# One-level Strassen–Winograd gate/up projection in the feed-forward block, with two-sided SBUF pools and the residual parked in DRAM

A Trainium2 kernel in Tile, reviewed for correctness before it was run.

## The reference

~~~python
import math
import jax, jax.numpy as jnp
from jax import lax
import numpy as np
D_MODEL = 2048
BATCH = 1
SEQ = 256
DEPTH = 1
HEAD_DIM = 128
H_A = 4
H_B = 6
H_C = 6
N_HEADS = H_A + H_B + H_C
H_SOFT = H_B + H_C
MIX_WIDTH = N_HEADS * HEAD_DIM
N_BRANCH = 3
D_FF = -(-(8 * D_MODEL) // (3 * 256)) * 256
Q_BLOCK = 128
MOBA_BLOCK = 256
MOBA_TOPK = 3
MOBA_Q_CHUNK = 32
DILATIONS = ((128, 1), (512, 4), (2048, 16))
BAND_BLOCK = 128
N_BUCKETS = 32
MAX_DISTANCE = 2048
RMS_EPS = 1e-6
NEG_INF = -1e30
kernel_name = 'hybrid_sb_moba_dilated_block'
def rmsnorm(x, g):
    xf = x.astype(jnp.float32)
    y = xf * lax.rsqrt(jnp.mean(xf * xf, axis=-1, keepdims=True) + RMS_EPS)
    return (y * g.astype(jnp.float32)).astype(x.dtype)
def t5_bucket(dist):
    max_exact = N_BUCKETS // 2
    d = jnp.maximum(dist, 0)
    df = jnp.maximum(d, 1).astype(jnp.float32)
    large = max_exact + (jnp.log(df / max_exact) / math.log(MAX_DISTANCE / max_exact)
                         * (N_BUCKETS - max_exact)).astype(jnp.int32)
    large = jnp.minimum(large, N_BUCKETS - 1)
    return jnp.where(d < max_exact, d, large)
def stick_breaking_attention(q, k, v):
    B, H, S, hd = q.shape
    scale = hd ** -0.5
    kpos = jnp.arange(S)
    def block(i):
        t0 = i * Q_BLOCK
        qb = lax.dynamic_slice_in_dim(q, t0, Q_BLOCK, axis=2)
        z = jnp.einsum('bhqd,bhkd->bhqk', qb, k).astype(jnp.float32) * scale
        qpos = t0 + jnp.arange(Q_BLOCK)
        past = kpos[None, :] < qpos[:, None]
        log_beta = jax.nn.log_sigmoid(z)
        log_1mb = jnp.where(past, jax.nn.log_sigmoid(-z), 0.0)
        after = lax.cumsum(log_1mb, axis=3, reverse=True) - log_1mb
        w = jnp.where(past, jnp.exp(log_beta + after), 0.0)
        return jnp.einsum('bhqk,bhkd->bhqd', w.astype(v.dtype), v)
    out = lax.map(block, jnp.arange(S // Q_BLOCK))
    return jnp.moveaxis(out, 0, 2).reshape(B, H, S, hd)
def moba_attention(q, k, v, bias_table):
    B, H, S, hd = q.shape
    nb = -(-S // MOBA_BLOCK)
    s_pad = nb * MOBA_BLOCK
    pad = ((0, 0), (0, 0), (0, s_pad - S), (0, 0))
    kp, vp = jnp.pad(k, pad), jnp.pad(v, pad)
    kblk = kp.reshape(B, H, nb, MOBA_BLOCK, hd)
    vblk = vp.reshape(B, H, nb, MOBA_BLOCK, hd)
    scale = hd ** -0.5
    bias_hb = bias_table.T.astype(jnp.float32)
    n_sel = min(MOBA_TOPK, nb - 1)
    own_blk = jnp.arange(S) // MOBA_BLOCK
    if n_sel > 0:
        kmean = jnp.mean(kblk, axis=3)
        gate = jnp.einsum('bhsd,bhnd->bhsn', q, kmean).astype(jnp.float32)
        fully_past = jnp.arange(nb)[None, :] < own_blk[:, None]
        gate = jnp.where(fully_past, gate, NEG_INF)
        _, sel = lax.top_k(gate, n_sel)
        sel_ok = sel < own_blk[:, None]
    b_idx = jnp.arange(B)[:, None, None, None]
    h_idx = jnp.arange(H)[None, :, None, None]
    in_blk = jnp.arange(MOBA_BLOCK)
    def chunk(i):
        t0 = i * MOBA_Q_CHUNK
        qc = lax.dynamic_slice_in_dim(q, t0, MOBA_Q_CHUNK, axis=2)
        tq = t0 + jnp.arange(MOBA_Q_CHUNK)
        b0 = (t0 // MOBA_BLOCK) * MOBA_BLOCK
        k_own = lax.dynamic_slice_in_dim(kp, b0, MOBA_BLOCK, axis=2)
        v_own = lax.dynamic_slice_in_dim(vp, b0, MOBA_BLOCK, axis=2)
        dist = tq[:, None] - (b0 + in_blk)[None, :]
        l_own = jnp.einsum('bhqd,bhkd->bhqk', qc, k_own).astype(jnp.float32) * scale
        l_own = jnp.where(dist >= 0, l_own + bias_hb[:, t5_bucket(dist)], NEG_INF)
        if n_sel == 0:
            p = jax.nn.softmax(l_own, axis=-1).astype(v.dtype)
            return jnp.einsum('bhqk,bhkd->bhqd', p, v_own)
        sc = lax.dynamic_slice_in_dim(sel, t0, MOBA_Q_CHUNK, axis=2)
        ok = lax.dynamic_slice_in_dim(sel_ok, t0, MOBA_Q_CHUNK, axis=2)
        k_sel = kblk[b_idx, h_idx, sc]
        v_sel = vblk[b_idx, h_idx, sc]
        dist_sel = tq[:, None, None] - (sc[..., None] * MOBA_BLOCK + in_blk)
        l_sel = jnp.einsum('bhqd,bhqnkd->bhqnk', qc, k_sel).astype(jnp.float32) * scale
        l_sel = l_sel + bias_hb[h_idx[..., None], t5_bucket(dist_sel)]
        n_past = n_sel * MOBA_BLOCK
        l_sel = jnp.where(ok[..., None], l_sel, NEG_INF).reshape(B, H, MOBA_Q_CHUNK, n_past)
        p = jax.nn.softmax(jnp.concatenate([l_sel, l_own], axis=-1), axis=-1).astype(v.dtype)
        o = jnp.einsum('bhqk,bhqkd->bhqd', p[..., :n_past],
                       v_sel.reshape(B, H, MOBA_Q_CHUNK, n_past, hd))
        return o + jnp.einsum('bhqk,bhkd->bhqd', p[..., n_past:], v_own)
    out = lax.map(chunk, jnp.arange(S // MOBA_Q_CHUNK))
    return jnp.moveaxis(out, 0, 2).reshape(B, H, S, hd)
def dilated_attention(q, k, v, bias_table):
    B, H, S, hd = q.shape
    scale = hd ** -0.5
    bb = BAND_BLOCK
    qi = jnp.arange(bb)[:, None]
    kj = jnp.arange(2 * bb)[None, :]
    delta = qi + bb - kj
    outs, lses = [], []
    for window, r in DILATIONS:
        span = window // r
        L = S // r
        nb = -(-L // bb)
        Lp = nb * bb
        def to_sub(t):
            t = t.reshape(B, H, L, r, hd).swapaxes(2, 3)
            return jnp.pad(t, ((0, 0), (0, 0), (0, 0), (0, Lp - L), (0, 0)))
        def band(t):
            t = jnp.pad(to_sub(t), ((0, 0), (0, 0), (0, 0), (bb, 0), (0, 0))).reshape(B, H, r, nb + 1, bb, hd)
            return jnp.concatenate([t[:, :, :, :-1], t[:, :, :, 1:]], axis=4)
        qs = to_sub(q).reshape(B, H, r, nb, bb, hd)
        kb, vb = band(k), band(v)
        key_idx = (jnp.arange(nb)[:, None, None] - 1) * bb + kj[None]
        mask = (delta >= 0) & (delta <= span) & (key_idx >= 0)
        bias = jnp.transpose(bias_table[t5_bucket(delta * r)], (2, 0, 1)).astype(jnp.float32)
        logits = jnp.einsum('bhrnqd,bhrnkd->bhrnqk', qs, kb).astype(jnp.float32) * scale
        logits = jnp.where(mask, logits + bias[:, None, None], NEG_INF)
        m = jnp.max(logits, axis=-1, keepdims=True)
        p = jnp.exp(logits - m)
        den = jnp.sum(p, axis=-1, keepdims=True)
        o = jnp.einsum('bhrnqk,bhrnkd->bhrnqd', (p / den).astype(v.dtype), vb)
        lse = (m + jnp.log(den))[..., 0]
        def from_sub(t):
            t = t.reshape((B, H, r, Lp) + t.shape[5:])[:, :, :, :L]
            return jnp.swapaxes(t, 2, 3).reshape((B, H, S) + t.shape[4:])
        outs.append(from_sub(o))
        lses.append(from_sub(lse))
    w = jax.nn.softmax(jnp.stack(lses, axis=0), axis=0)
    return jnp.einsum('gbhs,gbhsd->bhsd', w.astype(v.dtype), jnp.stack(outs, axis=0))
def hybrid_layer(x, g_mix, w_in, q_gain, k_gain, w_branch, w_out, g_ffn, w_gu, w_down, rel_bias):
    B, S, _ = x.shape
    h = rmsnorm(x, g_mix)
    proj = h @ w_in
    qkv = proj[..., :3 * MIX_WIDTH].reshape(B, S, 3, N_HEADS, HEAD_DIM)
    qkv = jnp.transpose(qkv, (2, 0, 3, 1, 4))
    q, k, v = qkv[0], qkv[1], qkv[2]
    gates = jax.nn.sigmoid(proj[..., 3 * MIX_WIDTH:].astype(jnp.float32)).astype(x.dtype)
    gates = gates.reshape(B, S, N_BRANCH, D_MODEL)
    o_a = stick_breaking_attention(q[:, :H_A], k[:, :H_A], v[:, :H_A])
    qn = rmsnorm(q[:, H_A:], q_gain[:, None, :])
    kn = rmsnorm(k[:, H_A:], k_gain[:, None, :])
    o_b = moba_attention(qn[:, :H_B], kn[:, :H_B], v[:, H_A:H_A + H_B], rel_bias[:, :H_B])
    o_c = dilated_attention(qn[:, H_B:], kn[:, H_B:], v[:, H_A + H_B:], rel_bias[:, H_B:])
    def flat(o):
        return jnp.transpose(o, (0, 2, 1, 3)).reshape(B, S, -1)
    ea, eb = H_A * HEAD_DIM, (H_A + H_B) * HEAD_DIM
    merged = (gates[:, :, 0] * (flat(o_a) @ w_branch[:ea])
              + gates[:, :, 1] * (flat(o_b) @ w_branch[ea:eb])
              + gates[:, :, 2] * (flat(o_c) @ w_branch[eb:]))
    x = x + merged @ w_out
    h2 = rmsnorm(x, g_ffn)
    gu = h2 @ w_gu
    x = x + (jax.nn.silu(gu[..., :D_FF]) * gu[..., D_FF:]) @ w_down
    return x
def setup_inputs(seed: int = 0) -> dict:
    key = jax.random.key(seed)
    ks = jax.random.split(key, 11)
    def nrm(k, shape, s):
        return jax.random.normal(k, shape, jnp.float32) * s
    return {
        'x': nrm(ks[0], (BATCH, SEQ, D_MODEL), 1.0),
        'g_mix': 1.0 + nrm(ks[1], (DEPTH, D_MODEL), 0.02),
        'w_in': nrm(ks[2], (DEPTH, D_MODEL, 3 * MIX_WIDTH + N_BRANCH * D_MODEL), D_MODEL ** -0.5),
        'q_gain': 1.0 + nrm(ks[3], (DEPTH, H_SOFT, HEAD_DIM), 0.02),
        'k_gain': 1.0 + nrm(ks[4], (DEPTH, H_SOFT, HEAD_DIM), 0.02),
        'w_branch': nrm(ks[5], (DEPTH, MIX_WIDTH, D_MODEL), (MIX_WIDTH / N_BRANCH) ** -0.5),
        'w_out': nrm(ks[6], (DEPTH, D_MODEL, D_MODEL), D_MODEL ** -0.5),
        'g_ffn': 1.0 + nrm(ks[7], (DEPTH, D_MODEL), 0.02),
        'w_gu': nrm(ks[8], (DEPTH, D_MODEL, 2 * D_FF), D_MODEL ** -0.5),
        'w_down': nrm(ks[9], (DEPTH, D_FF, D_MODEL), D_FF ** -0.5),
        'rel_bias': nrm(ks[10], (N_BUCKETS, H_SOFT), 0.5),
    }
def reference(x, g_mix, w_in, q_gain, k_gain, w_branch, w_out, g_ffn, w_gu, w_down, rel_bias):
    for l in range(DEPTH):
        x = hybrid_layer(x, g_mix[l], w_in[l], q_gain[l], k_gain[l], w_branch[l], w_out[l],
                         g_ffn[l], w_gu[l], w_down[l], rel_bias)
    return x
_drawn_inputs = setup_inputs
def setup_inputs(seed=0):
    import zlib
    import numpy as np
    out = dict(_drawn_inputs(seed))
    spreads = {}
    factors = {'g_mix': 5.4, 'q_gain': 8.0, 'k_gain': 8.0, 'g_ffn': 4.011}
    for name, (base, spread) in spreads.items():
        noise = np.random.default_rng([zlib.crc32(name.encode()), seed]).standard_normal(out[name].shape)
        drawn = base * np.exp(spread * noise) if base else spread * noise
        out[name] = __import__('jax').numpy.asarray(drawn.astype(out[name].dtype))
    for name, factor in factors.items():
        out[name] = (out[name] * factor).astype(out[name].dtype)
    return out
~~~

## The kernel before

This version passed the check below.

~~~python
from contextlib import ExitStack
import numpy as np
import concourse.bass as bass
import concourse.tile as tile
from concourse import mybir
from concourse._compat import with_exitstack
from concourse.masks import make_identity
F32 = mybir.dt.float32
F32R = mybir.dt.float32r
AF = mybir.ActivationFunctionType
ALU = mybir.AluOpType
AX = mybir.AxisListType
PSUM = bass.MemoryType.PSUM
DRAM = bass.MemoryType.DRAM
P = 128
D = 2048
S = 256
NT = S // P
KT = D // P
HD = 128
H_A, H_B, H_C = 4, 6, 6
NH = H_A + H_B + H_C
H_SOFT = H_B + H_C
D_FF = 5632
NF = D_FF // P
NB = 512
EPS = 1e-6
SCALE = HD ** -0.5
N_BUCKETS = 32
MAX_DISTANCE = 2048
NEG = -1e30
NDIST = 3 * P - 1
def distance_tables():
    d = 2 * P - 1 - np.arange(NDIST)
    exact = N_BUCKETS // 2
    df = np.maximum(d, 1).astype(np.float32)
    large = exact + (
        np.log(df / np.float32(exact)) / np.float32(np.log(MAX_DISTANCE / exact)) * np.float32(N_BUCKETS - exact)
    ).astype(np.int32)
    bucket = np.where(d < exact, np.maximum(d, 0), np.minimum(large, N_BUCKETS - 1))
    onehot = ((bucket[None, :] == np.arange(N_BUCKETS)[:, None]) & (d >= 0)[None, :]).astype(np.float32)
    count = (d <= P).astype(np.int64) + (d % 4 == 0) + (d % 16 == 0)
    causal = np.where(d >= 0, 0.0, NEG)
    dilated = np.where((d >= 0) & (count > 0), np.log(np.maximum(count, 1)), NEG)
    extra = np.concatenate([np.tile(causal, (H_B, 1)), np.tile(dilated, (H_C, 1))])
    return onehot, extra.astype(np.float32)
@with_exitstack
def hybrid_block(ctx: ExitStack, tc: tile.TileContext, x, g_mix, w_in, q_gain, k_gain, w_branch, w_out,
                 g_ffn, w_gu, w_down, rel_bias, onehot, extra, out):
    nc = tc.nc
    x, out = x[0], out[0]
    w_in, w_branch, w_out, w_gu, w_down = (w[0] for w in (w_in, w_branch, w_out, w_gu, w_down))
    consts = ctx.enter_context(tc.tile_pool(name="consts", bufs=1))
    wpool = ctx.enter_context(tc.tile_pool(name="wpool", bufs=3))
    small = ctx.enter_context(tc.tile_pool(name="small", bufs=2))
    acc = ctx.enter_context(tc.tile_pool(name="acc", bufs=4, space=PSUM))
    tr = ctx.enter_context(tc.tile_pool(name="tr", bufs=2, space=PSUM))
    att = ctx.enter_context(tc.tile_pool(name="att", bufs=1, space=PSUM))
    dram = ctx.enter_context(tc.tile_pool(name="dram", bufs=1, space=DRAM))
    gmix = consts.tile([KT, P], F32, name="gmix")
    nc.scalar.dma_start(gmix, g_mix[0].rearrange("(k p) -> k p", p=P))
    nc.scalar.preload_act_table_set("natural_log_exp_and_others")
    ident = consts.tile([P, P], F32, name="ident")
    make_identity(nc, ident)
    def split(hi, lo, src):
        nc.scalar.copy(hi, src)
        nc.vector.tensor_sub(lo, src, hi.bitcast(F32))
    def weights(w, row0, nk, col0, fine):
        for c in range(0, nk, 2):
            raw = wpool.tile([P, 2, NB], F32, name="w_raw", bufs=5)
            hi = wpool.tile([P, 2, NB], F32R, name="w_hi")
            lo = wpool.tile([P, 2, NB], F32R, name="w_lo")
            src = w[row0 + c * P: row0 + (c + 2) * P, col0: col0 + NB].rearrange("(k p) n -> p k n", p=P)
            if fine and c < 4:
                for k in range(2):
                    nc.sync.dma_start(raw[:, k, :], src[:, k, :])
                    split(hi[:, k, :], lo[:, k, :], raw[:, k, :])
                    yield c + k, hi[:, k, :], lo[:, k, :]
                continue
            nc.sync.dma_start(raw, src)
            split(hi, lo, raw)
            for k in range(2):
                yield c + k, hi[:, k, :], lo[:, k, :]
    stages, slow_stages = [], []
    def advance(queue):
        while queue:
            try:
                next(queue[0])
                return
            except StopIteration:
                queue.pop(0)
    def finish_stages(queue):
        while queue:
            advance(queue)
    def project(a_hi, a_lo, k0, w, row0, nk, col0, fine=False, last=1):
        ps = [acc.tile([P, NB], F32, name="ps") for _ in range(NT)]
        held = []
        for k, w_hi, w_lo in weights(w, row0, nk, col0, fine):
            if k % 2 == 0 and k:
                advance(stages)
                advance(slow_stages)
            held.append((k, w_hi, w_lo))
            if k < nk - last or k == nk - 1:
                for t in range(NT):
                    for kk, hi, lo in held:
                        ah = a_hi[:, k0 + kk, t * P:(t + 1) * P]
                        al = a_lo[:, k0 + kk, t * P:(t + 1) * P]
                        nc.tensor.matmul(ps[t], ah, hi, start=kk == 0, stop=False)
                        nc.tensor.matmul(ps[t], ah, lo, start=False, stop=False)
                        nc.tensor.matmul(ps[t], al, hi, start=False, stop=kk == nk - 1)
                held = []
        return ps
    def rsqrt_mean(dst, ss, n, cols):
        v = small.tile([P, cols], F32, name=f"rs_v{cols}")
        nc.vector.tensor_scalar(v, ss, 1.0 / n, EPS, op0=ALU.mult, op1=ALU.add)
        y = small.tile([P, cols], F32, name=f"rs_y{cols}")
        nc.scalar.activation(y, v, AF.Ln)
        nc.scalar.activation(y, y, AF.Exp, scale=-0.5)
        t = small.tile([P, cols], F32, name=f"rs_t{cols}")
        for it in range(2):
            nc.vector.tensor_mul(t, y, y)
            nc.vector.tensor_mul(t, t, v)
            nc.vector.tensor_scalar(t, t, -0.5, 1.5, op0=ALU.mult, op1=ALU.add)
            nc.vector.tensor_mul(dst if it else y, y, t)
    def transpose4(src):
        pt = tr.tile([P, 4, P], F32, name="tr")
        for i in range(4):
            nc.tensor.transpose(pt[:, i, :], src[:, i * P:(i + 1) * P], ident)
        return pt
    def to_columns(hi, lo, c, srcs):
        for t in range(NT):
            pt = transpose4(srcs[t])
            sl = slice(t * P, (t + 1) * P)
            split(hi[:, 4 * c:4 * c + 4, sl], lo[:, 4 * c:4 * c + 4, sl], pt)
            yield
    NPAR = KT + 2 * H_SOFT
    par = consts.tile([NPAR, P], F32, name="par")
    nc.gpsimd.dma_start(par[0:KT, :], g_ffn[0].rearrange("(k p) -> k p", p=P))
    nc.gpsimd.dma_start(par[KT:KT + H_SOFT, :], q_gain[0])
    nc.gpsimd.dma_start(par[KT + H_SOFT:NPAR, :], k_gain[0])
    hp = ctx.enter_context(tc.tile_pool(name="hp", bufs=1))
    h_hi = hp.tile([P, KT, S], F32R, name="h_hi")
    h_lo = hp.tile([P, KT, S], F32R, name="h_lo")
    xs = hp.tile([P, NT, D], F32, name="xs")
    ph1 = ExitStack()
    p1 = ph1.enter_context(tc.tile_pool(name="p1", bufs=1))
    o_hi = p1.tile([P, NH, S], F32R, name="o_hi")
    o_lo = p1.tile([P, NH, S], F32R, name="o_lo")
    pat = ExitStack()
    pa = pat.enter_context(tc.tile_pool(name="pa", bufs=2))
    def load_x(c):
        cols = slice(c * NB, (c + 1) * NB)
        for t in range(NT):
            nc.sync.dma_start(xs[:, t, cols], x[t * P:(t + 1) * P, cols])
    def to_h(src, c, t, g):
        pt = transpose4(src)
        tmp = wpool.tile([P, 4, P], F32, name="htmp", bufs=2)
        nc.vector.tensor_mul(tmp, pt, g[:, 4 * c:4 * c + 4, None].to_broadcast([P, 4, P]))
        split(h_hi[:, 4 * c:4 * c + 4, t * P:(t + 1) * P], h_lo[:, 4 * c:4 * c + 4, t * P:(t + 1) * P], tmp)
    ss1 = small.tile([P, NT, 4], F32, name="ss1", bufs=1)
    rstd = small.tile([P, NT], F32, name="rstd", bufs=1)
    g1 = consts.tile([P, KT], F32, name="g1")
    g2 = consts.tile([P, KT], F32, name="g2")
    gq = consts.tile([P, H_SOFT], F32, name="gq")
    load_x(0)
    pg = tr.tile([P, 4 * P], F32, name="tr")
    nc.tensor.transpose(pg[:, :KT], gmix, ident[:KT, :KT])
    nc.vector.tensor_copy(g1, pg[:, :KT])
    for t in range(NT):
        to_h(xs[:, t, 0:NB], 0, t, g1)
    def rest_of_x():
        for c in range(1, 4):
            load_x(c)
            yield
            for t in range(NT):
                to_h(xs[:, t, c * NB:(c + 1) * NB], c, t, g1)
            yield
        for c in range(4):
            for t in range(NT):
                junk = wpool.tile([P, NB], F32, name="junk", bufs=2)
                nc.scalar.activation(junk, xs[:, t, c * NB:(c + 1) * NB], AF.Square, accum_out=ss1[:, t, c:c + 1])
        sst = small.tile([P, NT], F32, name="sst", bufs=1)
        nc.vector.tensor_reduce(sst, ss1, op=ALU.add, axis=AX.X)
        rsqrt_mean(rstd, sst, D, NT)
    stages.append(rest_of_x())
    before = consts.tile([P, P], F32, name="before")
    nc.gpsimd.memset(before, 1.0)
    nc.gpsimd.affine_select(out=before, in_=before, compare_op=ALU.is_gt, fill=0.0, base=0,
                            pattern=[[1, P]], channel_multiplier=-1)
    neg_after = consts.tile([P, P], F32, name="neg_after")
    nc.gpsimd.memset(neg_after, -1.0)
    nc.gpsimd.affine_select(out=neg_after, in_=neg_after, compare_op=ALU.is_gt, fill=0.0, base=0,
                            pattern=[[-1, P]], channel_multiplier=1)
    neg_ones = consts.tile([P, P], F32, name="neg_ones")
    nc.gpsimd.memset(neg_ones, -1.0)
    oh_sb = pa.tile([N_BUCKETS, NDIST], F32, name="oh_sb", bufs=1)
    nc.gpsimd.dma_start(oh_sb, onehot)
    ex_sb = pa.tile([H_SOFT, NDIST], F32, name="ex_sb", bufs=1)
    nc.gpsimd.dma_start(ex_sb, extra)
    rb_sb = pa.tile([N_BUCKETS, H_SOFT], F32, name="rb_sb", bufs=1)
    nc.gpsimd.dma_start(rb_sb, rel_bias)
    bias = pa.tile([P, H_SOFT, S], F32, name="bias", bufs=1)
    def parameters():
        pp = tr.tile([P, 4 * P], F32, name="tr")
        nc.tensor.transpose(pp[:, :NPAR], par, ident[:NPAR, :NPAR])
        parT = consts.tile([P, NPAR], F32, name="parT")
        nc.vector.tensor_copy(parT, pp[:, :NPAR])
        nc.vector.tensor_copy(g2, parT[:, 0:KT])
        nc.vector.tensor_mul(gq, parT[:, KT:KT + H_SOFT], parT[:, KT + H_SOFT:NPAR])
        nc.vector.tensor_scalar(gq, gq, SCALE, None, op0=ALU.mult)
        yield
        pb = tr.tile([P, 4 * P], F32, name="tr")
        nc.tensor.matmul(pb[:H_SOFT, :NDIST], rb_sb, oh_sb, start=True, stop=True)
        nc.vector.tensor_add(ex_sb, ex_sb, pb[:H_SOFT, :NDIST])
        table = dram.tile([H_SOFT, P, NDIST], F32, name="table")
        nc.gpsimd.dma_start(table, ex_sb[:, None, :].to_broadcast([H_SOFT, P, NDIST]))
        nc.gpsimd.dma_start(bias, bass.AP(tensor=table.tensor, offset=table.offset + P - 1,
                                          ap=[[NDIST - 1, P], [P * NDIST, H_SOFT], [1, S]]))
    stages.append(parameters())
    W0, W1 = 2 * S, 2 * P
    def diag_blocks(a):
        return (a[:, 0:W0].rearrange("p (h q) -> p h q", h=2)[:, :, 0:P],
                a[:, W0:W0 + W1].rearrange("p (h q) -> p h q", h=2))
    def finish(h0, po):
        split(o_hi[:, h0:h0 + 2, :], o_lo[:, h0:h0 + 2, :], po)
    def stick_breaking(hl, qT, kT, v):
        z = att.tile([P, 2 * NB], F32, name="att")
        for i in range(2):
            nc.tensor.matmul(z[:, i * S:(i + 1) * S], kT[:, hl + i, 0:P], qT[:, hl + i, :], start=True, stop=True)
        for i in range(2):
            nc.tensor.matmul(z[:, W0 + i * P:W0 + (i + 1) * P], kT[:, hl + i, P:S], qT[:, hl + i, P:S],
                             start=True, stop=True)
        n = W0 + W1
        l = pa.tile([P, n], F32, name="p", bufs=1)
        nc.scalar.activation(l, z[:, :n], AF.Abs)
        nc.scalar.activation(l, l, AF.Exp, scale=-1.0)
        nc.scalar.activation(l, l, AF.Ln, bias=1.0)
        sp = pa.tile([P, n], F32, name="sb_sp", bufs=1)
        nc.vector.scalar_tensor_tensor(sp, z[:, :n], 0.0, l, op0=ALU.max, op1=ALU.add)
        lb = pa.tile([P, n], F32, name="sb_lb", bufs=1)
        nc.vector.scalar_tensor_tensor(lb, z[:, :n], 0.0, l, op0=ALU.min, op1=ALU.subtract)
        mask = before[:, None, :].to_broadcast([P, 2, P])
        for blk in diag_blocks(sp):
            nc.vector.tensor_mul(blk, blk, mask)
        yield
        yield
        yield
        c = att.tile([P, 2 * NB], F32, name="att")
        nc.tensor.matmul(c[:, 0:W0], neg_after, sp[:, 0:W0], start=True, stop=False)
        for i in range(2):
            nc.tensor.matmul(c[:, i * S + P:(i + 1) * S], neg_ones, sp[:, W0 + i * P:W0 + (i + 1) * P],
                             start=False, stop=i == 1)
        nc.tensor.matmul(c[:, W0:n], neg_after, sp[:, W0:n], start=True, stop=True)
        nc.vector.tensor_add(lb, lb, c[:, :n])
        nc.scalar.activation(lb, lb, AF.Exp)
        for blk in diag_blocks(lb):
            nc.vector.tensor_mul(blk, blk, mask)
        yield
        yield
        po = tr.tile([P, 2, S], F32, name="tr")
        for i in range(2):
            cols = slice((hl + i) * HD, (hl + i + 1) * HD)
            nc.tensor.matmul(po[:, i, :], v[:, 0, cols], lb[:, i * S:(i + 1) * S], start=True, stop=False)
            nc.tensor.matmul(po[:, i, P:S], v[:, 1, cols], lb[:, W0 + i * P:W0 + (i + 1) * P],
                             start=False, stop=True)
        finish(hl, po)
    def softmax_pair(h0, hl, qT, kT, v):
        hs = h0 - H_A
        s = att.tile([P, 2 * NB], F32, name="att")
        for i in range(2):
            nc.tensor.matmul(s[:, i * S:(i + 1) * S], qT[:, hl + i, P:S], kT[:, hl + i, :], start=True, stop=True)
        for i in range(2):
            nc.tensor.matmul(s[:, W0 + i * P:W0 + (i + 1) * P], qT[:, hl + i, 0:P], kT[:, hl + i, 0:P],
                             start=True, stop=True)
        n = W0 + W1
        p = pa.tile([P, n], F32, name="p", bufs=1)
        nc.vector.tensor_add(p[:, 0:W0].rearrange("p (h k) -> p h k", h=2),
                             s[:, 0:W0].rearrange("p (h k) -> p h k", h=2), bias[:, hs:hs + 2, :])
        nc.vector.tensor_add(p[:, W0:n].rearrange("p (h k) -> p h k", h=2),
                             s[:, W0:n].rearrange("p (h k) -> p h k", h=2), bias[:, hs:hs + 2, P:S])
        st = pa.tile([P, 3, 4], F32, name="sm_st")
        nc.vector.tensor_reduce(st[:, 0, 0:2], p[:, 0:W0].rearrange("p (h k) -> p h k", h=2), op=ALU.max,
                                axis=AX.X, negate=True)
        nc.vector.tensor_reduce(st[:, 0, 2:4], p[:, W0:n].rearrange("p (h k) -> p h k", h=2), op=ALU.max,
                                axis=AX.X, negate=True)
        spans = [slice(0, S), slice(S, W0), slice(W0, W0 + P), slice(W0 + P, n)]
        for j, sl in enumerate(spans):
            nc.scalar.activation(p[:, sl], p[:, sl], AF.Exp, bias=st[:, 0, j:j + 1], accum_out=st[:, 1, j:j + 1])
        nc.vector.reciprocal(st[:, 2, :], st[:, 1, :])
        for j, sl in enumerate(spans):
            nc.vector.tensor_scalar(p[:, sl], p[:, sl], st[:, 2, j:j + 1], None, op0=ALU.mult)
        for _ in range(5):
            yield
        pTs = []
        for i in range(2):
            pt = tr.tile([P, 4 * P], F32, name="tr")
            nc.tensor.transpose(pt[:, 0:P], p[:, W0 + i * P:W0 + (i + 1) * P], ident)
            nc.tensor.transpose(pt[:, P:2 * P], p[:, i * S:i * S + P], ident)
            nc.tensor.transpose(pt[:, 2 * P:3 * P], p[:, i * S + P:(i + 1) * S], ident)
            pT = pa.tile([P, 3 * P], F32, name="sm_pT")
            nc.scalar.copy(pT, pt[:, :3 * P])
            pTs.append(pT)
            yield
        yield
        po = tr.tile([P, 2, S], F32, name="tr")
        for i in range(2):
            cols = slice((hl + i) * HD, (hl + i + 1) * HD)
            nc.tensor.matmul(po[:, i, :], v[:, 0, cols], pTs[i][:, 0:S], start=True, stop=False)
            nc.tensor.matmul(po[:, i, P:S], v[:, 1, cols], pTs[i][:, S:3 * P], start=False, stop=True)
        finish(h0, po)
    def rows_to_columns(g, j, sbs, dst, rr):
        for t in range(NT):
            if g:
                sb3 = sbs[t].rearrange("p (h d) -> p h d", h=4)
                nc.vector.tensor_mul(sb3, sb3, rr[:, 4 * t:4 * t + 4, None].to_broadcast([P, 4, HD]))
        yield
        yield
        for t in range(NT):
            yield
            pt = transpose4(sbs[t])
            d = dst[:, :, t * P:(t + 1) * P]
            if j:
                nc.scalar.copy(d, pt)
            elif g:
                hs = 4 * g - H_A
                nc.vector.tensor_mul(d, pt, gq[:, hs:hs + 4, None].to_broadcast([P, 4, P]))
            else:
                nc.scalar.activation(d, pt, AF.Copy, scale=SCALE)
    def attention(g, qT, kT, v):
        for hl in (0, 2):
            if g:
                yield from softmax_pair(4 * g + hl, hl, qT, kT, v)
            else:
                yield from stick_breaking(hl, qT, kT, v)
            yield
    for g in range(4):
        v = pa.tile([P, NT, NB], F32, name="v")
        qkT = [pa.tile([P, 4, S], F32, name=f"{n}T") for n in "qk"]
        for j in range(2):
            ps = project(h_hi, h_lo, 0, w_in, 0, KT, j * NH * HD + g * NB, fine=g + j == 0)
            finish_stages(stages)
            ss = pa.tile([P, 4 * NT], F32, name="ss")
            sbs = []
            for t in range(NT):
                sb = pa.tile([P, NB], F32, name="qk_sb", bufs=4)
                nc.scalar.activation(sb, ps[t], AF.Copy, scale=rstd[:, t:t + 1])
                if g:
                    junk = wpool.tile([P, NB], F32, name="junk", bufs=2)
                    nc.vector.tensor_mul(junk, sb, sb)
                    nc.vector.tensor_reduce(ss[:, 4 * t:4 * t + 4], junk.rearrange("p (h d) -> p h d", h=4),
                                            op=ALU.add, axis=AX.X)
                sbs.append(sb)
            rr = pa.tile([P, 4 * NT], F32, name="rr")
            if g:
                rsqrt_mean(rr, ss, HD, 4 * NT)
            stages.append(rows_to_columns(g, j, sbs, qkT[j], rr))
        ps = project(h_hi, h_lo, 0, w_in, 0, KT, 2 * NH * HD + g * NB)
        finish_stages(stages)
        finish_stages(slow_stages)
        for t in range(NT):
            nc.scalar.activation(v[:, t, :], ps[t], AF.Copy, scale=rstd[:, t:t + 1])
        slow_stages.append(attention(g, *qkT, v))
    def gates_of(c):
        gts = []
        for b in range(3):
            ps = project(h_hi, h_lo, 0, w_in, 0, KT, 3 * NH * HD + b * D + c * NB)
            gt = p1.tile([P, NT, NB], F32, name=f"gate{b}")
            for t in range(NT):
                nc.scalar.activation(gt[:, t, :], ps[t], AF.Sigmoid, scale=rstd[:, t:t + 1])
            gts.append(gt)
        return gts
    gates = gates_of(0)
    finish_stages(slow_stages)
    pat.close()
    pm = ph1.enter_context(tc.tile_pool(name="pm", bufs=1))
    m_hi = pm.tile([P, KT, S], F32R, name="m_hi")
    m_lo = pm.tile([P, KT, S], F32R, name="m_lo")
    for c in range(4):
        if c:
            gates = gates_of(c)
        ms = [pm.tile([P, NB], F32, name=f"m{t}", bufs=2) for t in range(NT)]
        for b, (k0, nk) in enumerate(((0, H_A), (H_A, H_B), (H_A + H_B, H_C))):
            ps = project(o_hi, o_lo, k0, w_branch, k0 * P, nk, c * NB)
            for t in range(NT):
                gt = gates[b][:, t, :]
                if b == 0:
                    nc.vector.tensor_mul(ms[t], ps[t], gt)
                else:
                    tmp = pm.tile([P, NB], F32, name="mtmp", bufs=2)
                    nc.vector.tensor_mul(tmp, ps[t], gt)
                    nc.vector.tensor_add(ms[t], ms[t], tmp)
        stages.append(to_columns(m_hi, m_lo, c, ms))
    def next_h(c):
        for t in range(NT):
            to_h(xs[:, t, c * NB:(c + 1) * NB], c, t, g2)
            yield
    ss2 = small.tile([P, NT, 4], F32, name="ss2", bufs=1)
    for c in range(4):
        ps = project(m_hi, m_lo, 0, w_out, 0, KT, c * NB)
        for t in range(NT):
            xc = xs[:, t, c * NB:(c + 1) * NB]
            nc.vector.tensor_add(xc, ps[t], xc)
            junk = wpool.tile([P, NB], F32, name="junk", bufs=2)
            nc.scalar.activation(junk, xc, AF.Square, accum_out=ss2[:, t, c:c + 1])
        stages.append(next_h(c))
    sst2 = small.tile([P, NT], F32, name="sst2", bufs=1)
    nc.vector.tensor_reduce(sst2, ss2, op=ALU.add, axis=AX.X)
    rstd2 = small.tile([P, NT], F32, name="rstd2", bufs=1)
    rsqrt_mean(rstd2, sst2, D, NT)
    ph1.close()
    p2 = ctx.enter_context(tc.tile_pool(name="p2", bufs=1))
    a_hi = p2.tile([P, NF, S], F32R, name="a_hi")
    a_lo = p2.tile([P, NF, S], F32R, name="a_lo")
    for c in range(D_FF // NB):
        ps = project(h_hi, h_lo, 0, w_gu, 0, KT, c * NB)
        sg = [p2.tile([P, NB], F32, name=f"sg{t}", bufs=2) for t in range(NT)]
        for t in range(NT):
            nc.scalar.activation(sg[t], ps[t], AF.Silu, scale=rstd2[:, t:t + 1])
        ps = project(h_hi, h_lo, 0, w_gu, 0, KT, D_FF + c * NB)
        for t in range(NT):
            nc.vector.scalar_tensor_tensor(sg[t], ps[t], rstd2[:, t:t + 1], sg[t], op0=ALU.mult, op1=ALU.mult)
        stages.append(to_columns(a_hi, a_lo, c, sg))
    for c in range(4):
        ps = project(a_hi, a_lo, 0, w_down, 0, NF, c * NB, last=4 if c == 3 else 1)
        for t in range(NT):
            for half in range(2):
                n0 = half * (NB // 2)
                cols = slice(c * NB + n0, c * NB + n0 + NB // 2)
                nc.vector.tensor_add(xs[:, t, cols], ps[t][:, n0:n0 + NB // 2], xs[:, t, cols])
                (nc.sync if half else nc.scalar).dma_start(out[t * P:(t + 1) * P, cols], xs[:, t, cols])
_INS = ["x", "g_mix", "w_in", "q_gain", "k_gain", "w_branch", "w_out", "g_ffn", "w_gu", "w_down", "rel_bias"]
def kernel(**inputs):
    import concourse.bacc as bacc
    from concourse.bass_utils import run_bass_kernel_spmd
    nc = bacc.Bacc("TRN2", target_bir_lowering=False, num_devices=1)
    given = {name: np.ascontiguousarray(inputs[name]) for name in _INS}
    given["onehot"], given["extra"] = distance_tables()
    arrays, args = {}, []
    for name, a in given.items():
        arrays[f"in_{name}"] = a
        args.append(nc.dram_tensor(f"in_{name}", a.shape, mybir.dt.from_np(a.dtype), kind="ExternalInput").ap())
    args.append(nc.dram_tensor("out_0", (1, S, D), F32, kind="ExternalOutput").ap())
    with tile.TileContext(nc, schedule_with_timeline_sim=True) as tc:
        hybrid_block(tc, *args)
    r = run_bass_kernel_spmd(nc, [arrays], core_ids=[0])
    return r.results[0]["out_0"]
~~~

## The change

The change cuts tensor-engine work in the gate/up projection. For the first eight K-tiles it treats the two token halves, two K quarters and the gate/up column pair as a 2×2 block product and uses seven block multiplications instead of eight. The other eight K-tiles are multiplied normally into the same PSUM accumulators. To make room, SBUF pools now grow from both ends with tile-level reuse waits, the mid-layer residual is parked in DRAM as `x1`, and the activations are split into hi/lo only for the down projection.

~~~diff
--- before.py
+++ after.py
@@ -50,19 +50,24 @@
     nc = tc.nc
     x, out = x[0], out[0]
     w_in, w_branch, w_out, w_gu, w_down = (w[0] for w in (w_in, w_branch, w_out, w_gu, w_down))
     consts = ctx.enter_context(tc.tile_pool(name="consts", bufs=1))
-    wpool = ctx.enter_context(tc.tile_pool(name="wpool", bufs=3))
     small = ctx.enter_context(tc.tile_pool(name="small", bufs=2))
     acc = ctx.enter_context(tc.tile_pool(name="acc", bufs=4, space=PSUM))
     tr = ctx.enter_context(tc.tile_pool(name="tr", bufs=2, space=PSUM))
-    att = ctx.enter_context(tc.tile_pool(name="att", bufs=1, space=PSUM))
+    pat = ExitStack()
+    att = pat.enter_context(tc.tile_pool(name="att", bufs=1, space=PSUM))
     dram = ctx.enter_context(tc.tile_pool(name="dram", bufs=1, space=DRAM))
     gmix = consts.tile([KT, P], F32, name="gmix")
     nc.scalar.dma_start(gmix, g_mix[0].rearrange("(k p) -> k p", p=P))
     nc.scalar.preload_act_table_set("natural_log_exp_and_others")
     ident = consts.tile([P, P], F32, name="ident")
     make_identity(nc, ident)
+    def pool(stack, name, side, bufs=1):
+        return stack.enter_context(tc.tile_pool(name=name, bufs=bufs, side=side, reuse_waits="tile"))
+    hp_stack, ph1, pright = ExitStack(), ExitStack(), ExitStack()
+    px = pool(pright, "px", "right")
+    wpool = pool(pright, "wpool", "right", 3)
     def split(hi, lo, src):
         nc.scalar.copy(hi, src)
         nc.vector.tensor_sub(lo, src, hi.bitcast(F32))
     def weights(w, row0, nk, col0, fine):
@@ -137,18 +142,17 @@
     par = consts.tile([NPAR, P], F32, name="par")
     nc.gpsimd.dma_start(par[0:KT, :], g_ffn[0].rearrange("(k p) -> k p", p=P))
     nc.gpsimd.dma_start(par[KT:KT + H_SOFT, :], q_gain[0])
     nc.gpsimd.dma_start(par[KT + H_SOFT:NPAR, :], k_gain[0])
-    hp = ctx.enter_context(tc.tile_pool(name="hp", bufs=1))
+    hp = pool(hp_stack, "hp", "left")
     h_hi = hp.tile([P, KT, S], F32R, name="h_hi")
     h_lo = hp.tile([P, KT, S], F32R, name="h_lo")
-    xs = hp.tile([P, NT, D], F32, name="xs")
-    ph1 = ExitStack()
-    p1 = ph1.enter_context(tc.tile_pool(name="p1", bufs=1))
+    xs = px.tile([P, NT, D], F32, name="xs")
+    x1 = dram.tile([NT, P, D], F32, name="x1")
+    p1 = pool(ph1, "p1", "left")
     o_hi = p1.tile([P, NH, S], F32R, name="o_hi")
     o_lo = p1.tile([P, NH, S], F32R, name="o_lo")
-    pat = ExitStack()
-    pa = pat.enter_context(tc.tile_pool(name="pa", bufs=2))
+    pa = pool(pat, "pa", "left", 2)
     def load_x(c):
         cols = slice(c * NB, (c + 1) * NB)
         for t in range(NT):
             nc.sync.dma_start(xs[:, t, cols], x[t * P:(t + 1) * P, cols])
@@ -371,9 +375,10 @@
         return gts
     gates = gates_of(0)
     finish_stages(slow_stages)
     pat.close()
-    pm = ph1.enter_context(tc.tile_pool(name="pm", bufs=1))
+    acc2 = ctx.enter_context(tc.tile_pool(name="acc2", bufs=1, space=PSUM))
+    pm = pool(pright, "pm", "right")
     m_hi = pm.tile([P, KT, S], F32R, name="m_hi")
     m_lo = pm.tile([P, KT, S], F32R, name="m_lo")
     for c in range(4):
         if c:
@@ -389,46 +394,187 @@
                     tmp = pm.tile([P, NB], F32, name="mtmp", bufs=2)
                     nc.vector.tensor_mul(tmp, ps[t], gt)
                     nc.vector.tensor_add(ms[t], ms[t], tmp)
         stages.append(to_columns(m_hi, m_lo, c, ms))
+    finish_stages(stages)
+    ph1.close()
+    NW = 4
+    sp = pool(hp_stack, "sp", "left")
+    s_hi = sp.tile([P, 4, NW, P], F32R, name="s_hi")
+    s_lo = sp.tile([P, 4, NW, P], F32R, name="s_lo")
     def next_h(c):
         for t in range(NT):
             to_h(xs[:, t, c * NB:(c + 1) * NB], c, t, g2)
             yield
+        if c == 1:
+            yield from sums_of_h()
+    def sums_of_h():
+        def whole(t, kh):
+            w = pm.tile([P, NW, P], F32, name="hw", bufs=4)
+            k, q = slice(kh * NW, (kh + 1) * NW), slice(t * P, (t + 1) * P)
+            nc.vector.tensor_add(w, h_hi[:, k, q].bitcast(F32), h_lo[:, k, q].bitcast(F32))
+            return w
+        a21, a22 = whole(1, 0), whole(1, 1)
+        nc.vector.tensor_sub(a22, a21, a22)
+        split(s_hi[:, 0], s_lo[:, 0], a22)
+        yield
+        a11 = whole(0, 0)
+        nc.vector.tensor_sub(a21, a11, a21)
+        split(s_hi[:, 1], s_lo[:, 1], a21)
+        yield
+        nc.vector.tensor_sub(a22, a22, a11)
+        split(s_hi[:, 2], s_lo[:, 2], a22)
+        yield
+        a12 = whole(0, 1)
+        nc.vector.tensor_add(a22, a22, a12)
+        split(s_hi[:, 3], s_lo[:, 3], a22)
     ss2 = small.tile([P, NT, 4], F32, name="ss2", bufs=1)
     for c in range(4):
         ps = project(m_hi, m_lo, 0, w_out, 0, KT, c * NB)
         for t in range(NT):
             xc = xs[:, t, c * NB:(c + 1) * NB]
             nc.vector.tensor_add(xc, ps[t], xc)
+            nc.gpsimd.dma_start(x1[t, :, c * NB:(c + 1) * NB], xc)
             junk = wpool.tile([P, NB], F32, name="junk", bufs=2)
             nc.scalar.activation(junk, xc, AF.Square, accum_out=ss2[:, t, c:c + 1])
         stages.append(next_h(c))
+    finish_stages(stages)
     sst2 = small.tile([P, NT], F32, name="sst2", bufs=1)
     nc.vector.tensor_reduce(sst2, ss2, op=ALU.add, axis=AX.X)
     rstd2 = small.tile([P, NT], F32, name="rstd2", bufs=1)
     rsqrt_mean(rstd2, sst2, D, NT)
-    ph1.close()
-    p2 = ctx.enter_context(tc.tile_pool(name="p2", bufs=1))
-    a_hi = p2.tile([P, NF, S], F32R, name="a_hi")
-    a_lo = p2.tile([P, NF, S], F32R, name="a_lo")
+    pright.close()
+    p2 = pool(hp_stack, "p2", "left")
+    pw = ExitStack()
+    ar = pool(ctx, "ar", "right")
+    a = ar.tile([P, NF, S], F32, name="a")
+    wpool = pool(pw, "wgu", "right")
+    def load(w, k, col0):
+        raw = wpool.tile([P, 2, NB], F32, name="g_raw", bufs=11)
+        nc.sync.dma_start(raw, w[k * P:(k + 2) * P, col0:col0 + NB].rearrange("(k p) n -> p k n", p=P))
+        return raw
+    def parts(src):
+        hi = wpool.tile([P, 2, NB], F32R, name="g_hi", bufs=4)
+        lo = wpool.tile([P, 2, NB], F32R, name="g_lo", bufs=4)
+        split(hi, lo, src)
+        advance(stages)
+        return hi, lo
+    def product(ps, ah, al, wh, wl, start=False, stop=False):
+        how = dict(skip_group_check=True)
+        nc.tensor.matmul(ps, ah, wh, start=start, stop=False, **how)
+        nc.tensor.matmul(ps, ah, wl, start=False, stop=False, **how)
+        nc.tensor.matmul(ps, al, wh, start=False, stop=stop, **how)
+    def snapshot(ps, name):
+        sb = p2.tile([P, NB], F32, name=name)
+        nc.scalar.copy(sb, ps)
+        return sb
+    def project_pair(w, colA, colB):
+        G = NW // 2
+        cols = (colA, colB)
+        X = acc.tile([P, NB], F32, name="ps")
+        Y = acc.tile([P, NB], F32, name="ps")
+        Z = acc2.tile([P, NB], F32, name="z")
+        V = acc2.tile([P, NB], F32, name="v")
+        def of_h(t, kh):
+            return lambda i: (h_hi[:, kh * NW + i, t * P:(t + 1) * P], h_lo[:, kh * NW + i, t * P:(t + 1) * P])
+        def of_s(f):
+            return lambda i: (s_hi[:, f, i], s_lo[:, f, i])
+        def form(ps, lhs, srcs, start, stop):
+            for g in range(G):
+                wh, wl = parts(srcs[g])
+                for j in range(2):
+                    product(ps, *lhs(2 * g + j), wh[:, j], wl[:, j], start and g + j == 0, stop and g == G - 1 and j == 1)
+        def rest(n, k, p0, p1, start=(False, False), stop=False):
+            wh, wl = parts(load(w, k, cols[n]))
+            for t, ps in ((1, p1), (0, p0)):
+                for j in range(2):
+                    product(ps, *of_h(t, 0)(k + j), wh[:, j], wl[:, j], start[t] and j == 0, stop and j == 1)
+        def quarter(kh, n):
+            return [load(w, kh * NW + 2 * g, cols[n]) for g in range(G)]
+        ks = list(range(2 * NW, KT, 2))
+        b11 = quarter(0, 0)
+        form(X, of_h(0, 0), b11, True, True)
+        s1 = snapshot(X, "s1")
+        b21 = quarter(1, 0)
+        form(Y, of_h(0, 1), b21, True, False)
+        b12 = quarter(0, 1)
+        u = [wpool.tile([P, 2, NB], F32, name="u", bufs=3) for _ in range(G)]
+        for g in range(G):
+            nc.vector.tensor_add(u[g], b11[g], b12[g])
+        form(Z, of_s(0), u, True, True)
+        z5 = snapshot(Z, "z5")
+        b22 = quarter(1, 1)
+        rest(1, ks[0], Z, V, (False, True))
+        for g in range(G):
+            nc.vector.tensor_add(u[g], u[g], b22[g])
+        form(X, of_s(2), u, False, True)
+        x2 = snapshot(X, "x2")
+        rest(1, ks[1], Z, V)
+        rest(1, ks[2], Z, V)
+        for g in range(G):
+            nc.vector.tensor_add(b12[g], b12[g], b22[g])
+        form(X, of_s(1), b12, False, True)
+        x3 = snapshot(X, "x3")
+        rest(1, ks[3], Z, V, stop=True)
+        nc.vector.tensor_sub(z5, z5, x3)
+        c22 = p2.tile([P, NB], F32, name="c22")
+        nc.vector.tensor_add(c22, V, z5)
+        form(Z, of_s(3), b22, False, True)
+        c12 = p2.tile([P, NB], F32, name="c12")
+        nc.vector.tensor_sub(c12, Z, x2)
+        for k in ks[:2]:
+            rest(0, k, Y, X)
+        for g in range(G):
+            nc.vector.tensor_add(u[g], u[g], b21[g])
+        form(X, of_h(1, 1), u, False, False)
+        for k in ks[2:]:
+            rest(0, k, Y, X, stop=k == ks[-1])
+        c11 = p2.tile([P, NB], F32, name="c11")
+        nc.vector.tensor_add(c11, Y, s1)
+        return c11, X, c12, c22
+    def to_a(c, srcs):
+        for t in range(NT):
+            pt = transpose4(srcs[t])
+            nc.scalar.copy(a[:, 4 * c:4 * c + 4, t * P:(t + 1) * P], pt)
+            yield
     for c in range(D_FF // NB):
-        ps = project(h_hi, h_lo, 0, w_gu, 0, KT, c * NB)
+        g0, g1_, u0, u1 = project_pair(w_gu, c * NB, D_FF + c * NB)
         sg = [p2.tile([P, NB], F32, name=f"sg{t}", bufs=2) for t in range(NT)]
-        for t in range(NT):
-            nc.scalar.activation(sg[t], ps[t], AF.Silu, scale=rstd2[:, t:t + 1])
-        ps = project(h_hi, h_lo, 0, w_gu, 0, KT, D_FF + c * NB)
-        for t in range(NT):
-            nc.vector.scalar_tensor_tensor(sg[t], ps[t], rstd2[:, t:t + 1], sg[t], op0=ALU.mult, op1=ALU.mult)
-        stages.append(to_columns(a_hi, a_lo, c, sg))
+        for t, (g, u) in enumerate(((g0, u0), (g1_, u1))):
+            nc.scalar.activation(sg[t], g, AF.Silu, scale=rstd2[:, t:t + 1])
+            nc.vector.scalar_tensor_tensor(sg[t], u, rstd2[:, t:t + 1], sg[t], op0=ALU.mult, op1=ALU.mult)
+        stages.append(to_a(c, sg))
+    finish_stages(stages)
+    pw.close()
+    hp_stack.close()
+    pd = pool(ctx, "pd", "left")
+    wpool = pool(ctx, "wdown", "right", 3)
+    a_hi = [pd.tile([P, 4, S], F32R, name=f"a_hi{j}") for j in range(NF // 4)]
+    a_lo = [pd.tile([P, 4, S], F32R, name=f"a_lo{j}") for j in range(NF // 4)]
+    class Pieces:
+        def __init__(self, tiles):
+            self.tiles = tiles
+        def __getitem__(self, at):
+            return self.tiles[at[1] // 4][:, at[1] % 4, at[2]]
+    def split_a():
+        for j in range(NF // 4):
+            split(a_hi[j], a_lo[j], a[:, 4 * j:4 * j + 4, :])
+            yield
+    first = split_a()
+    next(first)
+    stages.append(first)
     for c in range(4):
-        ps = project(a_hi, a_lo, 0, w_down, 0, NF, c * NB, last=4 if c == 3 else 1)
+        xc = [pd.tile([P, NB], F32, name=f"xc{t}", bufs=2) for t in range(NT)]
+        for t in range(NT):
+            nc.scalar.dma_start(xc[t], x1[t, :, c * NB:(c + 1) * NB])
+        ps = project(Pieces(a_hi), Pieces(a_lo), 0, w_down, 0, NF, c * NB, last=4 if c == 3 else 1)
         for t in range(NT):
             for half in range(2):
                 n0 = half * (NB // 2)
-                cols = slice(c * NB + n0, c * NB + n0 + NB // 2)
-                nc.vector.tensor_add(xs[:, t, cols], ps[t][:, n0:n0 + NB // 2], xs[:, t, cols])
-                (nc.sync if half else nc.scalar).dma_start(out[t * P:(t + 1) * P, cols], xs[:, t, cols])
+                cols = slice(n0, n0 + NB // 2)
+                nc.vector.tensor_add(xc[t][:, cols], ps[t][:, cols], xc[t][:, cols])
+                (nc.sync if half else nc.scalar).dma_start(
+                    out[t * P:(t + 1) * P, c * NB + n0:c * NB + n0 + NB // 2], xc[t][:, cols])
 _INS = ["x", "g_mix", "w_in", "q_gain", "k_gain", "w_branch", "w_out", "g_ffn", "w_gu", "w_down", "rel_bias"]
 def kernel(**inputs):
     import concourse.bacc as bacc
     from concourse.bass_utils import run_bass_kernel_spmd
~~~

## The check

The check is the build for the chip, then a run in the instruction-level simulator with its race detector on. The run must end, and the outputs must be finite and agree with the reference within bounds. The ways it can end:

A. it passes
B. a data race: two accesses to the same memory (SBUF, PSUM or DRAM) that nothing orders, a PSUM bank conflict among them
C. a semaphore race: a wait that different increments can meet, or an increment or clear that is not ordered with a wait and can change what the wait sees
D. deadlock or hang: instructions wait on each other for ever, whether the build finds the cycle, the simulator stops, or the run times out
E. NaN or inf turns up in an output or on the way
F. wrong values: finite, but they differ from the reference by more than the check allows
G. a read of memory that was never written or still holds another tile's data, or an access out of bounds
H. the build refuses the kernel: no space, an operand or instruction that the hardware rules do not allow, or a check of the builder such as low-precision accumulation
I. the chip stops the program with an error

## The review, before the run

**Algebra.** `sums_of_h` stores S0=A21−A22, S1=A11−A21, S2=A21−A22−A11 and S3=S2+A12. The weight sums are B11+B12, then +B22, then +B21, plus B12+B22.
- X holds A11B11, then adds S2·T2 (`x2`), then S1·(B12+B22) (`x3`), then A22·T4. That is C21.
- `z5 - x3` plus V is C22. Z = S0·(B11+B12) + rest + S3·B22, and minus `x2` it is C12. Y + `s1` is C11.
- All four expand correctly. The order `c11, X, c12, c22` matches `g0, g1_, u0, u1`.

**K coverage.** `quarter` loads tiles 0–3 and 4–7. `ks` is 8, 10, 12, 14, two tiles each. `rest(1, …)` feeds Z and V; `rest(0, …)` feeds Y and X. Each tile is counted once per output.

**PSUM flags.** X, Y, Z and V each get one start. V's comes from `(False, True)`, where index 1 is its token half. X and Z resume with start=False after a stop and a snapshot. The Trainium skill's PSUM page says `last_mm` has no effect and a synchronised mid-group read is allowed, so the bits stay set and the sum continues. Each accumulator owns a bank, so no other start clears it.

**PSUM space.** `acc` 4 + `tr` 2 + `att` 2 = 8 banks. `att` closes with `pat` after `finish_stages(slow_stages)`; `acc2` then takes two banks for z and v.

**SBUF space, bytes per partition, against 212992 (208 KiB).**
- Attention: about 212192, the same tiles as the passing version.
- Branch merge: about 204700.
- Gate/up: left 75680 (constants 4000, `hp` 32768, `sp` 16384, `p2` 22528); right 135168 (`a` 45056, `wgu` 90112). Total 210848.
- Down: about 192400.

All fit. Each side is closed in LIFO order.

**Slots.** A trip loads 16 `g_raw` tiles into 11 slots. At most 7 are live in code order: b21, b12 and b22 at two each, plus one `rest` tile. `b21` lives until the T4 addition, yet later loads still find free slots. `g_hi`/`g_lo` are used at once. `u` needs two of three per trip. `hw` makes exactly four tiles for four slots. The single-buffered `s1`, `z5`, `x2`, `x3` and `c*` are consumed within their trip. No cycle.

**Order of stages.** `sums_of_h` runs inside `next_h(1)`, after h tiles 0–7 are rewritten and long before `project_pair`. `finish_stages(stages)` precedes each of `ph1.close()`, `pright.close()` and `pw.close()`, so no generator touches a closed pool. `to_a` gets 22 advances per trip and needs three. `split_a` makes group j by k=2j; the down projection needs it at k=4j. `Pieces` indexes k//4 and k%4 correctly.

**In-place updates.** `u[g]` and `b12[g]` are modified after their earlier readers (for `u[g]` the split copies and subtractions, for `b12[g]` the addition into `u[g]`) through tracked tiles. The snapshot copies are ordered before X and Z resume by the same tracking.

**Residual.** `nc.gpsimd.dma_start(x1[t, …], xc)` follows the add on `xs`. `xc` reloads the same slice, with the dependency carried by the DRAM tile. `xs` is reused only after its DMA readers release it.

**Uninitialised reads.** `a`, `s_hi`/`s_lo` and all `a_hi`/`a_lo` pieces are fully written before being read.

**Numerics.** The sums are rebuilt in fp32 and split again, so the three-product scheme stays near fp32. Intermediates are roughly three times larger (S2·T2), which costs a few rounding units. No vector instruction takes two PSUM inputs. Every F32R matmul operand comes from an F32R write.

**Least trust.** Reuse across sides with `reuse_waits="tile"`: `pm` and `wgu` cover bytes that `pa` held on the left. This relies on overlap being tracked by address. The second doubtful place is resuming accumulation under `skip_group_check=True`. Neither shows a concrete break: every old tile's last access precedes the new pool in code.

A 0.77, B 0.04, C 0.01, D 0.04, E 0.01, F 0.05, G 0.03, H 0.05, I 0.00

Forecast: A

## The result

The version passed the check. It also gave the right result on a Trainium2 chip.

## Which parts matter

Each of these was run through the same check:

- the change without its part at lines 410 to 430 (from `ph1.close()`) of the kernel before: was refused by the build ("FailWithoutRetryException: tile pool 'px' is still open when its TileContext ends; release it before the context ends (for a tc.tile(), call free() on the tile) /   line 478, in kernel: with tile.TileContext(nc, schedule_with_timeline_sim=True) as tc:")

## Why

The run passed with the race detector on, and the output was also right on a chip. The one ablation restores the old lines from `ph1.close()` onward. It shows only that `pright` must be closed by hand: `hp_stack, ph1, pright = ExitStack(), ExitStack(), ExitStack()` are not entered in `ctx`, and the build refused the kernel with `px` open. What follows comes from the code; each "slip" is not run.

**Algebra.** X grows as A11B11, then S2·(B11+B12+B22), then S1·(B12+B22), then A22·(B11+B12+B21+B22), which collapses to A21B11+A22B21. The snapshots fall between these steps. `z5 = snapshot(Z, "z5")` precedes `rest(1, ks[0], Z, V, (False, True))`, so `z5` holds only S0·(B11+B12). Slip: taken after that call, it would carry part of C12 into `c22`, giving finite wrong values.

**Scaling.** S1 = A11−A21 mixes token halves whose `rstd2` differ. This is harmless because h is stored without that scale, and `rstd2[:, t:t + 1]` is applied only to the recombined results.

**Resumed accumulation.** X is started once, by `form(X, of_h(0, 0), b11, True, True)`; later forms pass start=False. By the Trainium skill's PSUM page, `last_mm` clears nothing, so later products add, and a synchronised read in the middle is allowed. X, Y, Z and V each have their own bank. Slip: start=True on the S2 form would overwrite A11B11.

**Order of h and its sums.** `if c == 1: yield from sums_of_h()` runs after `next_h(0)` and `next_h(1)` have rewritten K-tiles 0–7. Slip: at c == 0 it would read tiles 4–7 as the first norm left them, finite but wrong.

**Weight slots.** At the load in `rest(1, ks[0], …)`, `b21`, `b12` and `b22` hold six `g_raw` slots, so seven are needed and eleven exist. Slip: with six, that load waits for a slot. The holders were loaded earlier in code, but their last readers come later: the addition of `b21` and the splits of `b12` and `b22` wait on `g_hi` tiles that follow this call's own `g_hi` in tag order. That is a cycle the build would find.

**SBUF.** Gate/up is the tightest of the new phases: about 75680 bytes on the left and 135168 on the right, 210848 of about 212992 per partition. Slip: a twelfth `g_raw` slot adds 4096 bytes and no longer fits. The build accepted eleven.

**Closed pools.** `finish_stages(stages)` stands before `ph1.close()`, `pright.close()` and `pw.close()`, so no queued generator uses a dead pool or meets the rebound `wpool`. In the down projection, `next(first)` writes group 0, and the advance at k = 2j writes group j before k = 4j reads it. Slip: without `next(first)`, the first matmuls read an unwritten tile.

**Residual.** `x1` is a DRAM tile written from `xs` after the add and read into `xc`; the tile's dependency tracking orders the two.

**Not settled.** What `reuse_waits="tile"` and `skip_group_check=True` do inside is not shown; the pass shows only that this use was clean. The error margin, the speed, and the need for each remaining part were not measured in any run shown.

## On a chip

A simulator pass leaves open how the chip treats accumulation resumed after `stop` and a mid-group read, and other interleavings of engines and DMAs. The skill's PSUM page supports the first, and the one chip run shown gave the right result. It does not cover other inputs or timings.

## The review in hindsight

The forecast of A was right. The deciding steps were expanding all four outputs from the actual order of in-place updates and snapshots, and checking that X and Z resume with start=False in banks of their own. The byte counts per phase closed the space question: 210848 for gate/up agrees with the tile shapes.

Three places left something unsaid.
- "Each side is closed in LIFO order" checked the order but not that each stack outside `ctx` is closed at all. The left-out-part run shows that the build enforces this.
- The slot paragraph ends "No cycle" after counting seven live tiles of eleven. It does not say why fewer than seven slots would lock, which is the tag order of `g_hi`.
- It did not say why mixing token halves with different `rstd2` is safe. The answer is that the scale is applied after recombination.

None of these changed the outcome.

## What to carry to other kernels

When a matrix product is recast as fewer block products, expand every output from the order of in-place updates and snapshots, and check that any per-row scale is applied to the operand before the block sums or to the recombined result, not to the products in between. Where an accumulator is read and then resumed, check that the read is ordered against the matmuls before and after it, that of its own matmuls only the first clears the bits, and that no other group starts in its bank and quadrants meanwhile. When pools are opened on stacks outside the main context, check that each one is closed before the context ends; the build refuses an SBUF pool left open.
